# A change to a kernel

A Trainium2 kernel in Tile. Each change is traced through the code before it is run; then its result is given, and at the end why.

## The inputs

From the reference program:

~~~python
D_MODEL = 1024
BATCH = 1
SEQ = 256
DEPTH = 1
CHUNK = 64
Q_BLOCK = 128
EPS = 1e-6
MLSTM_HEADS = 4
MLSTM_HD = D_MODEL // MLSTM_HEADS
MLSTM_W = MLSTM_HEADS * MLSTM_HD
CONV_K = 4
DIFF_HEADS = 8
DIFF_HD = D_MODEL // (2 * DIFF_HEADS)
DIFF_W = DIFF_HEADS * 2 * DIFF_HD
RET_HEADS = 4
RET_HD = D_MODEL // RET_HEADS
RET_W = RET_HEADS * RET_HD
FFN_HIDDEN = -(-8 * D_MODEL // (3 * 256)) * 256
IN_SIZES = (MLSTM_W, MLSTM_W, MLSTM_W, MLSTM_W, MLSTM_HEADS, MLSTM_HEADS,
            DIFF_W, DIFF_W, DIFF_W,
            RET_W, RET_W, RET_W, RET_W,
            3 * D_MODEL)
N_IN = sum(IN_SIZES)
DEPTH_2 = 2
GRID_W = 64
CTX_LEN = 256
N_MIXERS = 2
N_A = (DEPTH_2 + 1) // 2
N_B = DEPTH_2 // 2
D_MIX = D_MODEL
CHUNK_2 = 128
CM_GROUPS = 8
CM_GROUP_DIM = D_MIX // CM_GROUPS
SSM_GROUP = 16
SSM_GROUPS = D_MIX // SSM_GROUP
SSM_STATE = 64
PEER_HEADS = 8
PEER_KEYS = 128
PEER_EXPERTS = PEER_KEYS * PEER_KEYS
PEER_TOPK = 16
PEER_DKEY = 512
PEER_DHALF = PEER_DKEY // 2
def setup_inputs(seed=0):
    out = dict(first_inputs(seed))
    for name, value in second_inputs(seed + 1).items():
        if name != "x":
            out[name + "_2"] = value
    return out
def setup_inputs(seed=0):
    import zlib
    import numpy as np
    out = dict(_drawn_inputs(seed))
    spreads = {}
    factors = {'ctx_2': 64.0,
     'c_ctx_2': 64.0,
     'ada_b_2': 4.336,
     'norm1_g_2': 8.0,
     'norm2_g_2': 8.0,
     'final_g_2': 7.388,
     'cm_ln_g_2': 8.0,
     'cm_ln_b_2': 8.0,
     'cm_b_s_2': 8.0,
     'ssm_lam_re_2': 64.0,
     'ssm_lam_im_2': 44.328,
     'ssm_log_step_2': 56.384,
     'ssm_b_re_2': 64.0,
     'ssm_b_im_2': 64.0,
     'ssm_c_re_2': 64.0,
     'ssm_c_im_2': 64.0,
     'peer_w_q_2': 5.151,
     'peer_keys_2': 5.132,
     'peer_u_2': 5.716,
     'peer_v_2': 5.097}
    for name, (base, spread) in spreads.items():
        noise = np.random.default_rng([zlib.crc32(name.encode()), seed]).standard_normal(out[name].shape)
        drawn = base * np.exp(spread * noise) if base else spread * noise
        out[name] = __import__('jax').numpy.asarray(drawn.astype(out[name].dtype))
    for name, factor in factors.items():
        out[name] = (out[name] * factor).astype(out[name].dtype)
    return out
~~~

## The kernel

This version passes the check below. Parts that the changes do not touch are left out, as marked.

~~~python
import math
from contextlib import ExitStack
import numpy as np
import concourse.bass as bass
import concourse.tile as tile
from concourse import bacc, mybir
from concourse._compat import with_exitstack
from concourse.bass_utils import run_bass_kernel_spmd
F32 = mybir.dt.float32
F32R = mybir.dt.float32r
I32 = mybir.dt.int32
U32 = mybir.dt.uint32
AF = mybir.ActivationFunctionType
ALU = mybir.AluOpType
AX = mybir.AxisListType
P = 128
S = 256
D = 1024
KD = 8
NT = 2
EPS = 1e-6
BIG = 3.0e38
FH = 22
LOW = 10**7
SPLB = 3
POOL1 = (1, 4, 7, 10, 13)
ACT1 = (2, 6, 11)
EVAC_V = ()
GAT = 3
UNITS = 12
CAND = [(0, 1, 16), (1, 1, 8), (2, 2, 5), (4, 4, 3), (8, 8, 1)]
NCAND = sum(r * n for _, r, n in CAND)
class Weights:
    def __init__(self, c, src, n, size=4096):
        self.per = n // 2
        self.tiles = []
        self.n = 2048 // self.per
        for h in range(2):
            lo, hi = h * 2048, min(size, (h + 1) * 2048)
            if lo >= hi:
                break
            t = c.wp.tile([P, 2048], F32, tag="w", name="w")
            c.nc.sync.dma_start(t[:, : hi - lo], src[:, lo:hi])
            self.tiles.append(t)
    def __getitem__(self, i):
        j = i % self.per
        return self.tiles[i // self.per][:, j * self.n : (j + 1) * self.n]
    def rows(self, i, n):
        j = i % self.per
        return self.tiles[i // self.per][:, j * self.n : (j + n) * self.n]
class Ctx:
    def __init__(self, tc, I, pools):
        self.tc = tc
        self.nc = tc.nc
        self.I = I
        self.__dict__.update(pools)
        self.flip = 0
        self.lo_turn = 0
        self.lo_pool = 0.0
    def clone(self, **pools):
        c = Ctx(self.tc, self.I, {})
        c.__dict__.update(self.__dict__)
        c.__dict__.update(pools)
        return c
    def low(self):
        return self.tc.high_priority(-LOW)
    def ps(self, pool=None):
        return (pool or self.psum).tile([P, 512], F32, tag="b", name="psb")
    def w(self, src, n, size=4096):
        return Weights(self, src, n, size)
    def half(self):
        return self.tmp.tile([P, 512], F32, tag="half", name="half")
    def setup(self):
        nc, I, pers = self.nc, self.I, self.pers
        def load(name, shape):
            t = pers.tile(shape, F32, name=name)
            nc.scalar.dma_start(t, I[name])
            return t
        cv = pers.tile([P, KD, 2], F32, name="cvec")
        nc.sync.dma_start(cv, I["cvec"])
        self.sc = pers.tile([P, KD, 2], F32, name="sc")
        nc.scalar.activation(self.sc, cv, AF.Silu)
        self.sc4 = pers.tile([P, KD, 4], F32R, name="sc4")
# ... lines 84 to 110 left out
    def rstd(self, ss, n, width):
        nc = self.nc
        r = self.sm.tile([P, width], F32, tag=f"rstd{width}", name="rstd")
        nc.vector.tensor_scalar(r, ss, 1.0 / n, EPS, ALU.mult, ALU.add)
        nc.scalar.activation(r, r, AF.Sqrt)
        nc.vector.reciprocal(r, r)
        return r
    def sumsq(self, parts):
        nc = self.nc
        ss = self.sm.tile([P, NT, 2], F32, tag="ss", name="ss")
        for t in range(NT):
            for cc in range(2):
                nc.scalar.activation(self.half(), parts[t][cc], AF.Square, accum_out=ss[:, t, cc : cc + 1])
        s1 = self.sm.tile([P, NT], F32, tag="s1", name="s1")
        nc.vector.tensor_tensor(s1, ss[:, :, 0], ss[:, :, 1], ALU.add)
        return s1
# ... lines 127 to 146 left out
    def rows_scaled(self, src, r, t, cc):
        xh = self.half()
        sv = src[:, t, cc * 512 : (cc + 1) * 512]
        self.flip ^= 1
        if self.flip:
            self.nc.scalar.mul(xh, sv, r[:, t : t + 1])
        else:
            self.nc.vector.tensor_scalar(xh, sv, r[:, t : t + 1], None, ALU.mult)
        return xh
# ... lines 156 to 173 left out
    def norm_h3(self, pool, src, scale, bias=None, perm=False):
        hh, hl = (pool.tile([P, KD, S], F32R, tag=f"hs{j}", name=f"hs{j}") for j in range(2))
        def put(t, cc, full):
            o = (slice(None), slice(4 * cc, 4 * cc + 4), slice(t * P, (t + 1) * P))
            self.nc.scalar.copy(hh[o], full)
            self.nc.vector.tensor_tensor(hl[o], full, hh[o].bitcast(F32), ALU.subtract)
        self.norm_feat(src, scale, bias, put, perm)
        return hh, hl
    def transpose_h3(self, pool, src, tags, scale=None):
        nc = self.nc
        hh, hl = (pool.tile([P, KD, S], F32R, tag=t, name=t) for t in tags)
# ... lines 185 to 201 left out
    def split(self, src, pool=None, tag="sp", n=1024, bufs=SPLB):
        nc = self.nc
        pool = pool or self.spl
        hi = pool.tile([P, n], F32R, tag=tag + "h", name=tag + "h", bufs=bufs)
        lo = pool.tile([P, n], F32R, tag=tag + "l", name=tag + "l", bufs=bufs)
# ... lines 207 to 214 left out
    def mm_tok(self, ps, w, hT, t):
        for k in range(KD):
            self.nc.tensor.matmul(ps, hT[:, k, t * P : (t + 1) * P], w[k], start=k == 0, stop=k == KD - 1)
# ... lines 218 to 232 left out
    def mm3_feat(self, ps, block, h3):
        hh, hl = h3
        mm = self.nc.tensor.matmul
        wh, wl = self.split(block)
        for k in range(KD):
            ks = slice(k * P, (k + 1) * P)
            mm(ps, wh[:, ks], hh[:, k, :], start=k == 0, stop=False)
            mm(ps, wh[:, ks], hl[:, k, :], start=False, stop=False)
            mm(ps, wl[:, ks], hh[:, k, :], start=False, stop=k == KD - 1)
    def bcast_row(self, pool, src, n, tag):
        t = pool.tile([P, n], F32, tag=tag, name=tag)
        self.nc.scalar.dma_start(t, src.partition_broadcast(P))
        return t
def first_norm(c, x, pool):
    g = pool.tile([P, 4, KD], F32, name="gains")
    c.nc.scalar.dma_start(g, c.I["norm_gains_t"])
    return g, c.norm_h3(pool, x, g[:, 0, :])
def first_block(c, x, g, h3, hp, fill):
    nc, I = c.nc, c.I
    tc = c.tc
    with ExitStack() as ctx:
        b1 = ctx.enter_context(tc.tile_pool(name="b1", bufs=1))
        conv = b1.tile([P, 16, 4], F32, name="conv")
        nc.scalar.dma_start(conv, I["conv_t"])
        wg = b1.tile([P, KD, 8], F32, name="wg")
        nc.scalar.dma_start(wg, I["w_gate"])
        gbi = b1.tile([4, 1], F32, name="gbi")
        gbf = b1.tile([4, 1], F32, name="gbf")
        nc.scalar.dma_start(gbi, I["gate_bias"][0])
        nc.scalar.dma_start(gbf, I["gate_bias"][1])
        y = b1.tile([P, NT, D], F32, name="y")
        def gates(branch):
            sgs = []
            for cc in range(2):
                gs = c.mm3_tok(c.w(I["w_in_t"][10 + 2 * branch + cc], KD), h3, c.psum2)
                for t in range(NT):
                    sg = b1.tile([P, 512], F32, tag="sg", name="sg", bufs=4)
                    nc.scalar.activation(sg, gs[t], AF.Sigmoid)
                    sgs.append(sg)
            return sgs
        def gated(branch, sgs, o3, first):
            for cc in range(2):
                os_ = c.mm3_tok(c.w(I["w_branch_t"][branch, cc], KD), o3)
                for t in range(NT):
                    sg, po = sgs[cc * 2 + t], os_[t]
                    ys = y[:, t, cc * 512 : (cc + 1) * 512]
                    if first:
                        nc.vector.tensor_tensor(ys, sg, po, ALU.mult)
                    else:
                        nc.vector.tensor_tensor(sg, sg, po, ALU.mult)
                        nc.vector.tensor_tensor(ys, ys, sg, ALU.add)
        def tok_out(i, dst, func=None):
            for cc in range(2):
                outs = c.mm3_tok(c.w(I["w_in_t"][i + cc], KD), h3)
                for t in range(NT):
                    dst(t, cc, outs[t])
        def feat_out(i, dst):
            for cc in range(2):
                wt = c.w(I["w_in_f"][i + cc], 4)
                for f in range(4):
                    ps = c.ps()[:, :S]
                    c.mm3_feat(ps, wt[f], h3)
                    dst(cc * 4 + f, ps)
        sgs = gates(0)
        with tc.tile_pool(name="ml", bufs=1) as ml:
            pg = c.ps()
            pf = c.ps()
            wgs = c.split(wg.rearrange("p k j -> p (k j)"), ml, "wg", 64, 1)
            wgh, wgl = (w.rearrange("p (k j) -> p k j", k=KD) for w in wgs)
            for js, o in ((slice(0, 4), pg[:4, :S]), (slice(4, 8), pf[:4, :S])):
                for k in range(KD):
                    nc.tensor.matmul(o, wgh[:, k, js], h3[0][:, k, :], start=k == 0, stop=False)
                    nc.tensor.matmul(o, wgh[:, k, js], h3[1][:, k, :], start=False, stop=False)
                    nc.tensor.matmul(o, wgl[:, k, js], h3[0][:, k, :], start=False, stop=k == KD - 1)
            gi = ml.tile([4, S], F32, name="gi")
            zf = ml.tile([4, S], F32, name="zf")
            nc.vector.tensor_scalar(gi, pg[:4, :S], gbi, None, ALU.add)
            nc.vector.tensor_scalar(zf, pf[:4, :S], gbf, None, ALU.add)
            az = ml.tile([4, S], F32, tag="az", name="az")
# ... lines 312 to 314 left out
            lf = ml.tile([4, S], F32, name="lf")
            nc.vector.scalar_tensor_tensor(lf, zf, 0.0, az, ALU.min, ALU.subtract)
            ones = ml.tile([4, S], F32, name="ones4")
# ... lines 318 to 331 left out
            gt = ml.tile([P, NT, 2, 4], F32, name="gt")
            nc.vector.tensor_copy(gt.rearrange("p t a h -> p (t a h)"), pt[:, : NT * 8])
            causal = ml.tile([P, P], F32, name="causal")
            nc.scalar.dma_start(causal, I["causal"])
            qk = [ml.tile([P, KD, S], F32, tag=f"mqk{j}", name=f"mqk{j}") for j in range(2)]
            for j in range(2):
                def conv_silu(f, ps, j=j):
                    wv = conv[:, j * 8 + f, :]
                    a = ml.tile([P, S], F32, tag="cv", name="cv", bufs=2)
                    nc.vector.tensor_scalar(a, ps, wv[:, 3:4], None, ALU.mult)
                    for s in range(1, 4):
                        nc.vector.scalar_tensor_tensor(
                            a[:, s:], ps[:, : S - s], wv[:, 3 - s : 4 - s], a[:, s:], ALU.mult, ALU.add
                        )
                    nc.scalar.activation(qk[j][:, f, :], a, AF.Silu)
                feat_out(2 * j, conv_silu)
            v = ml.tile([P, NT, 4, 260], F32, name="mv")
            nc.vector.memset(v[:, :, :, 256:260], 1.0)
            def put_v(t, cc, ps):
                c.evac(v[:, t, 2 * cc : 2 * cc + 2, :256], ps.rearrange("p (h e) -> p h e", h=2))
            tok_out(0, put_v)
            so = ml.tile([P, NT, D], F32, name="so")
            tok_out(2, lambda t, cc, ps: nc.scalar.activation(so[:, t, cc * 512 : (cc + 1) * 512], ps, AF.Sigmoid))
            num = y
            den = ml.tile([P, NT, 4], F32, name="den")
            ssq = ml.tile([P, NT, 4], F32, name="ssq")
            for h in range(4):
                pm = c.ps()
                nc.tensor.matmul(pm[:, :S], c.ident[:4, h : h + 1].to_broadcast([4, P]), mu, start=True, stop=True)
                sw = ml.tile([P, NT, S], F32, tag="sw", name="sw", bufs=2)
                for st in range(NT):
                    t0 = st * P
                    n = S - t0
                    e = ml.tile([P, S], F32, tag="ew", name="ew", bufs=2)
# ... lines 366 to 387 left out
            dn = ml.tile([P, NT, 4], F32, name="dn")
# ... lines 389 to 402 left out
        with tc.tile_pool(name="rt", bufs=1) as rt:
            qT = rt.tile([P, KD, S], F32, tag="rq", name="rq")
            kT = rt.tile([P, KD, S], F32, tag="rk", name="rk")
            feat_out(8, lambda f, ps: c.evac(qT[:, f, :], ps))
            feat_out(10, lambda f, ps: c.evac(kT[:, f, :], ps))
            v = rt.tile([P, NT, D], F32, name="rv")
            tok_out(6, lambda t, cc, ps: c.evac(v[:, t, cc * 512 : (cc + 1) * 512], ps))
            so = rt.tile([P, NT, D], F32, name="rso")
            tok_out(8, lambda t, cc, ps: nc.scalar.activation(so[:, t, cc * 512 : (cc + 1) * 512], ps, AF.Silu))
            ssq = rt.tile([P, NT, 4], F32, name="rssq")
            num = rt.tile([P, NT, D], F32, name="rnum")
            for h in range(4):
                sw = rt.tile([P, NT, S], F32, tag="rsw", name="rsw", bufs=2)
                decay = rt.tile([P, S], F32, tag="decay", name="decay", bufs=2)
# ... lines 417 to 444 left out
        with ExitStack() as dctx:
            df0 = dctx.enter_context(tc.tile_pool(name="df0", bufs=1))
            df = df0
            sub = df.tile([P, 1], F32, name="sub")
            nc.scalar.dma_start(sub, I["diff_subln_t"])
            ls = df.tile([P, 2], F32, name="ls")
            nlam = df.tile([P, 1], F32, name="nlam")
            LAM_INIT = 0.8 - 0.6 * math.exp(-0.3 * 0)
            with tc.tile_pool(name="lm", bufs=1) as lm:
                lmb = lm.tile([P, 4, 64], F32, name="lmb")
                nc.scalar.dma_start(lmb, I["diff_lambda"].partition_broadcast(P))
                pr = lm.tile([P, 2, 64], F32, name="pr")
# ... lines 457 to 461 left out
            df = dctx.enter_context(tc.tile_pool(name="df", bufs=1))
            dist = df.tile([P, 384], F32, name="dist")
            nc.scalar.dma_start(dist, I["diff_dist"])
            qT = df.tile([P, KD, S], F32, tag="dq", name="dq")
            kT = df.tile([P, KD, S], F32, tag="dk", name="dk")
            feat_out(4, lambda f, ps: c.evac(qT[:, f, :], ps))
            feat_out(6, lambda f, ps: c.evac(kT[:, f, :], ps))
            v = df.tile([P, NT, D], F32, name="dv")
            tok_out(4, lambda t, cc, ps: c.evac(v[:, t, cc * 512 : (cc + 1) * 512], ps))
            ssq = df.tile([P, NT, 8], F32, name="dssq")
            num = df.tile([P, NT, D], F32, name="dnum")
            for h in range(8):
                slope = 2.0 ** (-8.0 * (h + 1.0) / 8)
                s = df.tile([P, 2, 384], F32, tag="ds", name="ds", bufs=2)
# ... lines 476 to 484 left out
                mx = c.sm.tile([P, NT, 2], F32, tag="mx", name="mx")
                sm = c.sm.tile([P, NT, 2], F32, tag="smx", name="smx")
# ... lines 487 to 497 left out
                a = df.tile([P, 384], F32, tag="da", name="da", bufs=2)
# ... lines 499 to 505 left out
                aT = df.tile([P, 384], F32, tag="daT", name="daT", bufs=2)
# ... lines 507 to 527 left out
        ob = ctx.enter_context(tc.tile_pool(name="ob", bufs=1))
        gb = ob.tile([P, 2, D], F32, name="gb")
        for j in range(2):
            nc.scalar.dma_start(gb[:, j, :], I["norm_gains"][2 * j + 1 : 2 * j + 2, :].partition_broadcast(P))
        def add_norm(acc, j):
            r = c.rstd(c.sumsq(acc), D, NT)
            for t in range(NT):
                for cc in range(2):
                    cs = slice(cc * 512, (cc + 1) * 512)
                    tt = c.half()
                    nc.vector.scalar_tensor_tensor(tt, acc[t][cc], r[:, t : t + 1], gb[:, j, cs], ALU.mult, ALU.mult)
                    nc.vector.tensor_tensor(x[:, t, cs], x[:, t, cs], tt, ALU.add)
# ... lines 540 to 545 left out
        add_norm(acc, 0)
        h3 = c.norm_h3(hp, x, g[:, 2, :])
        acc = [[c.ps() for _ in range(2)] for _ in range(NT)]
        fh = {}
        SKEW = 1
        with tc.tile_pool(name="ff", bufs=1) as fp:
            for i in range(FH + SKEW):
                if i < FH:
                    if i % 2 == 0:
                        wi = c.w(I["w_ffn_in_f"][i // 2], 4)
                    ps = c.ps(c.psum2)
                    for a in range(2):
                        c.mm3_feat(ps[:, a * S : (a + 1) * S], wi[2 * (i % 2) + a], h3)
                    sl = fp.tile([P, S], F32, tag="fg", name="fg", bufs=2)
# ... lines 560 to 570 left out
def acc_mm(c, acc, a3, b3, first, last):
    for t in range(NT):
        ts_ = slice(t * P, (t + 1) * P)
        for j, (a, b) in enumerate(((a3[0], b3[0]), (a3[0], b3[1]), (a3[1], b3[0]))):
            for cc in range(2):
                c.nc.tensor.matmul(
                    acc[t][cc], a[:, ts_], b[:, cc * 512 : (cc + 1) * 512],
                    start=first and j == 0, stop=last and j == 2,
                )
def modulation(c, layer, modT, chunks, parts=False):
    nc, I = c.nc, c.I
    n = 4 if parts else 2
    for ch in chunks:
        wt = c.w(I["ada_w_t"][layer, ch], KD)
        ps = c.ps()
        if parts:
            for k2 in range(KD // 2):
                for j, w in enumerate(c.split(wt.rows(2 * k2, 2))):
                    for kk in range(2):
                        k = 2 * k2 + kk
                        nc.tensor.matmul(
                            ps[:4, :], c.sc4[:, k, :], w[:, kk * 512 : (kk + 1) * 512],
                            start=k == 0 and j == 0, stop=k == KD - 1 and j == 1,
                        )
        else:
            for k in range(KD):
                nc.tensor.matmul(ps[:2, :], c.sc[:, k, :], wt[k], start=k == 0, stop=k == KD - 1)
        row = c.half()[:n, :]
        c.evac(row, ps[:n, :], eng=None if parts else "a")
        pt = c.ps()
        for b in range(4):
            nc.tensor.transpose(pt[:, b * n : (b + 1) * n], row[:, b * P : (b + 1) * P], c.ident[:n, :n])
        m = modT[:, ch * 4 : ch * 4 + 4, :]
        bias = c.adab[:, layer, ch * 4 : ch * 4 + 4]
        pv = pt[:, : 4 * n].rearrange("p (b j) -> p b j", b=4)
        if parts:
            nc.vector.tensor_tensor(m, pv[:, :, 0:4:2], bias.unsqueeze(2).to_broadcast([P, 4, 2]), ALU.add)
            nc.vector.tensor_tensor(m, m, pv[:, :, 1:4:2], ALU.add)
        else:
            for b in range(4):
                c.evac(m[:, b, :], pv[:, b, :], bias=bias[:, b : b + 1], eng="a")
def norm_scale(c, modT, j, which, gain):
    a = c.pers.tile([P, KD], F32, tag="nscale", name="nscale", bufs=4)
    i = 1 if which == 0 else 4
    c.nc.vector.scalar_tensor_tensor(a, modT[:, i * 8 : i * 8 + 8, j], 1.0, gain, ALU.add, ALU.mult)
    i -= 1
    return a, modT[:, i * 8 : i * 8 + 8, j]
def gate_bcast(c, modT, j, which, pool, tag="gate"):
    nc = c.nc
    i = 2 if which == 0 else 5
    g = pool.tile([P, D], F32, tag=tag, name="gate", bufs=1)
    for half in range(2):
        ps = c.ps()
        for b in range(4):
            col = modT[:, i * 8 + half * 4 + b, j : j + 1].to_broadcast([P, P])
            nc.tensor.matmul(ps[:, b * P : (b + 1) * P], col, c.ident, start=True, stop=True)
        c.evac(g[:, half * 512 : (half + 1) * 512], ps)
    return g
def gated_add(c, x, gate, t, cc, val):
    nc = c.nc
    cs = slice(cc * 512, (cc + 1) * 512)
    tt = c.half()
    nc.vector.tensor_tensor(tt, val, gate[:, cs], ALU.mult)
    nc.vector.tensor_tensor(x[:, t, cs], x[:, t, cs], tt, ALU.add)
def chunk_mixer(c, hp, h3, x, gate):
    nc, I = c.nc, c.I
    with c.tc.tile_pool(name="cm", bufs=1) as cm:
        lng = c.bcast_row(cm, I["cm_ln"][0:1, :], D, "lng")
        lnb = c.bcast_row(cm, I["cm_ln"][1:2, :], D, "lnb")
        ws = cm.tile([P, 8, P], F32, name="ws")
        nc.scalar.dma_start(ws, I["cm_w_s_t"])
        bs = cm.tile([P, 8], F32, name="bs")
        nc.scalar.dma_start(bs, I["cm_b_s_t"])
        u = cm.tile([P, NT, D], F32, name="cu")
        v = cm.tile([P, NT, D], F32, name="cv")
# ... lines 646 to 650 left out
        mv = cm.tile([P, NT, 2], F32, name="cmv")
        r = cm.tile([P, NT], F32, name="cmr")
        for t in range(NT):
            st = c.sm.tile([P, 2, 6], F32, tag="bn", name="bn")
# ... lines 655 to 679 left out
        for cc in range(2):
            outs = c.mm3_tok(c.w(I["cm_w_out_t"][cc], KD), u3)
            for t in range(NT):
                gated_add(c, x, gate, t, cc, outs[t])
def fuse_keys(c, layer, pool):
    nc, I = c.nc, c.I
    md = c.dram.tile([4, P, 4096], F32, name=f"wqk{layer}")
    for h in range(8):
        wt = c.w(I["wq_t"][layer, h], 2)
        dst = md[h // 2].rearrange("p (k j m) -> p k j m", k=KD, j=4)
        for a in range(2):
            ks = pool.tile([P, 2, P], F32, tag="ks", name="ks", bufs=2)
            nc.sync.dma_start(ks, I["keys_t"][layer, h, :, a])
            st = pool.tile([P, KD, P], F32, tag="mst", name="mst", bufs=1)
            wv = wt[a].rearrange("p (t d) -> p t d", t=2)
            for k4 in range(2):
                ps = c.ps()
                for b in range(4):
                    k = 4 * k4 + b
                    for kt in range(2):
                        nc.tensor.matmul(
                            ps[:, b * P : (b + 1) * P], wv[:, kt, k * P : (k + 1) * P], ks[:, kt, :],
                            start=kt == 0, stop=kt == 1,
                        )
                nc.scalar.copy(st[:, 4 * k4 : 4 * k4 + 4, :], ps.rearrange("p (b m) -> p b m", b=4))
            nc.scalar.dma_start(dst[:, :, 2 * (h % 2) + a, :], st)
    return md
def peer_route(c, md, h3, pool, side=None):
    nc, I = c.nc, c.I
    ids = pool.tile([P, NT, P], F32, tag="pids", name="pids")
    gts = pool.tile([P, NT, P], F32, tag="pgts", name="pgts")
    with c.tc.tile_pool(name="rt", bufs=2, side=side) as rp:
        for hp in range(4):
            outs = c.mm3_tok(c.w(md[hp], KD), h3)
            v16 = rp.tile([P, 2, 4, 16], F32, tag="v16", name="v16")
            i16 = rp.tile([P, 2, 4, 16], U32, tag="i16", name="i16")
# ... lines 716 to 723 left out
            cand = rp.tile([P, 4, NCAND], F32, tag="cand", name="cand")
            cid = rp.tile([P, 4, NCAND], F32, tag="cid", name="cid")
# ... lines 726 to 735 left out
            top = rp.tile([P, 4, 16], F32, tag="top", name="top")
            ti = rp.tile([P, 4, 16], U32, tag="ti", name="ti")
# ... lines 738 to 741 left out
            for b in range(4):
                eq = rp.tile([P, 16, NCAND], F32, tag="eq", name="eq")
# ... lines 744 to 750 left out
            ex = rp.tile([P, 4, 16], F32, tag="ex", name="ex")
            nc.vector.tensor_tensor(ex, top, top[:, :, 0:1].to_broadcast([P, 4, 16]), ALU.subtract)
            nc.scalar.activation(ex, ex, AF.Exp)
            sm = rp.tile([P, 4], F32, tag="gsum", name="gsum")
# ... lines 755 to 762 left out
def top16(c, s, v, i, pool, n):
    nc = c.nc
    s2 = pool.tile([P, P], F32, tag="s2", name="s2")
    nc.vector.max(v[:, 0:8], s)
    nc.vector.match_replace(s2[:, :n], v[:, 0:8], s, -BIG)
    nc.vector.max_index(i[:, 0:8], v[:, 0:8], s)
    nc.vector.max(v[:, 8:16], s2[:, :n])
    nc.vector.max_index(i[:, 8:16], v[:, 8:16], s2[:, :n])
def peer_sparse(c, h, idx, gts, x, gate, sp, units, more):
    nc, I = c.nc, c.I
    act = sp.tile([P, NT, P], F32, name="act")
    def gather(tab, t, s):
        gt = sp.tile([P, D], F32, tag="gat", name="gat", bufs=GAT)
        nc.gpsimd.indirect_dma_start(
            out=gt, out_offset=None, in_=tab, in_offset=bass.IndirectOffsetOnAxis(ap=idx[:, t, s : s + 1], axis=0)
        )
        return gt
    for t in range(NT):
        acc = sp.tile([P, D], F32, tag="pacc", name="pacc")
        nc.vector.memset(acc, 0.0)
        for hd in range(8):
# ... lines 784 to 795 left out
            for s in range(hd * 16, hd * 16 + 16):
                gt = gather(I["peer_v_rows"], t, s)
                nc.vector.scalar_tensor_tensor(acc, gt, act[:, t, s : s + 1], acc, ALU.mult, ALU.add)
        g = gate(sp, "gat_g")
        for cc in range(2):
            gated_add(c, x, g, t, cc, acc[:, cc * 512 : (cc + 1) * 512])
GQ = 8
NQ = P // GQ
RES = 2
NB = 16
def peer_dense(c, layer, h3, md, x, gate, hp, fill=None, between=None, ahead=0):
    nc, I = c.nc, c.I
    tc = c.tc
    with ExitStack() as ctx:
        pg = ctx.enter_context(tc.tile_pool(name="pg", bufs=1))
        c.lo_pool = 0.5
        gt = pg.tile([P, RES, NB, GQ, 16], F32, name="gq")
        spill = c.dram.tile([NQ - RES, P, NB, GQ * 16], F32, name=f"gspill{layer}")
        sl = pg.tile([P, 4, S], F32, name="slots")
        pd = ctx.enter_context(tc.tile_pool(name="pd", bufs=1))
        with tc.tile_pool(name="pi", bufs=1) as pi:
            ids, gts = peer_route(c, md, h3, pi)
            with tc.tile_pool(name="pk", bufs=1) as pk:
                ii = pk.tile([P, NT, P], I32, name="ii")
                nc.vector.tensor_copy(ii, ids)
                k12 = pk.tile([P, 2, NT, P], I32, name="k12")
                nc.vector.tensor_scalar(k12[:, 0], ii, 7, None, ALU.logical_shift_right)
                nc.vector.tensor_scalar(k12[:, 1], ii, 127, None, ALU.bitwise_and)
                kf = pk.tile([P, 2, NT, P], F32, name="kf")
# ... lines 825 to 833 left out
        po2 = ctx.enter_context(tc.tile_pool(name="po2", bufs=2))
        with tc.tile_pool(name="pr", bufs=1) as pr:
            for nb in range(NB):
                stg = pr.tile([P, NQ - RES, GQ, 16], F32, tag="gstg", name="gstg", bufs=2)
                for n4 in range(4):
                    ps = c.ps()
                    n0 = nb * 16 + n4 * 4
                    o2 = po2.tile([P, 4, P], F32, tag="o2", name="o2")
# ... lines 842 to 845 left out
                    for i in range(4):
                        n = n0 + i
                        o1 = pr.tile([P, P], F32, tag="o1", name="o1", bufs=6)
# ... lines 849 to 866 left out
        if between is not None:
            between(po2.tile([P, 4, P], F32, tag="o2", name="o2"))
        acc = [[c.ps() for _ in range(2)] for _ in range(NT)]
        NBLK = P
        SKEW = 2
        wsp = {}
        A = {}
        def up(k):
            nonlocal ub
            if k % 4 == 0:
                ub = c.w(I["peer_u_t"][layer, k // 4], 4)
            ps = c.ps(c.psum2)[:, :S]
            c.mm3_feat(ps, ub[k % 4], h3)
            w = pd.tile([P, S], F32, tag="pw", name="pw", bufs=2 + ahead)
            nc.scalar.activation(w, ps, AF.Gelu_apprx_tanh)
            A[k] = w
        def mid(k):
            q = k // GQ
            G = gt[:, q % RES]
            if k % GQ == 0 and q >= RES:
                nc.sync.dma_start(G, spill[q - RES].rearrange("p b (k n) -> p b k n", k=GQ))
            w = A.pop(k)
            wv = w.rearrange("p (b n) -> p b n", b=NB)
            nc.vector.tensor_tensor(wv, wv, G[:, :, k % GQ, :], ALU.mult)
            wsp[k] = c.split(w, pd, "ws", S, SKEW + 1)
        def down(k):
            nonlocal vb
            if k % 4 == 0:
                vb = c.w(I["peer_v_t"][layer, k // 4], 4)
            acc_mm(c, acc, wsp.pop(k), c.split(vb[k % 4]), k == 0, k == NBLK - 1)
# ... lines 897 to 899 left out
                up(k)
            if 0 <= k - ahead < NBLK:
                mid(k - ahead)
            if k - ahead - SKEW >= 0:
                down(k - ahead - SKEW)
        g = gate(pg)
        for t in range(NT):
            for cc in range(2):
                gated_add(c, x, g, t, cc, acc[t][cc])
TWO_PI = 2.0 * math.pi
CW1 = 6.28125
# ... lines 911 to 914 left out
MAGIC = 12582912.0
NP = 4
NS = 32 // NP
def ssm_build(c, pool, sb):
    nc, I, tc = c.nc, c.I, c.tc
    A1 = pool.tile([P, 32, 2, 2], F32, name="A1")
    A2 = pool.tile([P, 32, 2, 2], F32, name="A2")
    md = c.dram.tile([NS // 2, P, NP * 1024], F32, name="ssm_m")
    gd = c.dram.tile([NS, P, NP * 512], F32, name="ssm_g")
    td = c.dram.tile([P, 4096], F32, name="ssm_t")
    eng = nc.gpsimd
    W = 64
    par = sb.tile([P, 3, W], F32, name="par")
    nc.scalar.dma_start(par, I["ssm_par"])
    lr, li = par[:, 0], par[:, 1]
    dsk = sb.tile([P, 32], F32, name="dsk")
    nc.scalar.dma_start(dsk, I["ssm_d_t"])
    def small(name):
        return sb.tile([P, W], F32, name=name)
    def tt(o, a, bb, op):
        eng.tensor_tensor(o, a, bb, op)
    step, mag, phi, k, r, t1, t2 = (small(f"s{i}") for i in range(7))
    xi = sb.tile([P, W], I32, name="xi")
    def exp(o, x, n, q):
# ... lines 939 to 950 left out
        nc.vector.tensor_tensor(o, o, xi.bitcast(F32), ALU.mult)
    exp(step, par[:, 2], t1, t2)
    tt(mag, lr, step, ALU.mult)
    nc.vector.tensor_copy(phi, mag)
    exp(mag, phi, t1, t2)
    tt(phi, li, step, ALU.mult)
    nc.vector.tensor_scalar(k, phi, 1.0 / TWO_PI, MAGIC, ALU.mult, ALU.add)
# ... lines 958 to 967 left out
    pw = sb.tile([P, 5, 2, W], F32, name="pw")
# ... lines 969 to 972 left out
    cr, ci = small("cr"), small("ci")
    tt(t1, lr, lr, ALU.mult)
    tt(t2, li, li, ALU.mult)
    tt(den, t1, t2, ALU.add)
    nc.vector.reciprocal(den, den)
    nc.vector.tensor_scalar(am1, ar, -1.0, None, ALU.add)
    tt(t1, am1, lr, ALU.mult)
    tt(t2, ai, li, ALU.mult)
    tt(cr, t1, t2, ALU.add)
    tt(cr, cr, den, ALU.mult)
    tt(t1, ai, lr, ALU.mult)
    tt(t2, am1, li, ALU.mult)
    tt(ci, t1, t2, ALU.subtract)
    tt(ci, ci, den, ALU.mult)
    def cmul(ore, oim, xr, xi, yr, yi, w1, w2):
        tt(w1, xr, yr, ALU.mult)
        tt(w2, xi, yi, ALU.mult)
        tt(ore, w1, w2, ALU.subtract)
        tt(w1, xr, yi, ALU.mult)
        tt(w2, xi, yr, ALU.mult)
        tt(oim, w1, w2, ALU.add)
    for n in (2, 3, 4):
        cmul(pw[:, n, 0], pw[:, n, 1], pw[:, n - 1, 0], pw[:, n - 1, 1], ar, ai, t1, t2)
    for j in range(2):
        src = pw[:, 4, j].rearrange("p (d q) -> p q d", d=2)
# ... lines 998 to 1003 left out
    mt = sb.tile([P, NP, 2, 2, 4, 2, 16], F32, name="mt")
    gb = sb.tile([P, NP, 2, 2, 5, 2, 16], F32, name="gb")
# ... lines 1006 to 1008 left out
    for q in range(NS):
        b = sb.tile([P, 2, 2, NP, 16], F32, tag="sbb", name="sbb", bufs=2)
        cc_ = sb.tile([P, 2, 2, NP, 16], F32, tag="scc", name="scc", bufs=2)
        nc.scalar.dma_start(b, I["ssm_b_t"][q])
        nc.scalar.dma_start(cc_, I["ssm_c_t"][q])
        def bc(v):
            v = v.rearrange("p (d q) -> p d q", d=2)[:, :, q * NP : (q + 1) * NP]
            return v.unsqueeze(3).to_broadcast(shp)
        w1 = sb.tile(shp, F32, tag="w1", name="w1", bufs=2)
        w2 = sb.tile(shp, F32, tag="w2", name="w2", bufs=2)
        cur = None
        for n in range(4):
            nx = sb.tile([P, 2, 2, NP, 16], F32, tag="pb", name="pb", bufs=2)
            if n == 0:
                cmul(nx[:, 0], nx[:, 1], bc(cr), bc(ci), b[:, 0], b[:, 1], w1, w2)
            else:
                cmul(nx[:, 0], nx[:, 1], cur[:, 0], cur[:, 1], bc(ar), bc(ai), w1, w2)
            cur = nx
            for d in range(2):
                ti = 3 - n if d == 0 else n
                for g2 in range(2):
                    hp = slice(g2 * 64, g2 * 64 + 64)
                    for ri in range(2):
                        c.evac(mt[hp, :, d, ri, ti, g2, :], cur[hp, ri, d], eng="a")
        cur = None
        for n in range(5):
            nx = sb.tile([P, 2, 2, NP, 16], F32, tag="pb", name="pb", bufs=2)
# ... lines 1036 to 1038 left out
            else:
                cmul(nx[:, 0], nx[:, 1], cur[:, 0], cur[:, 1], bc(ar), bc(ai), w1, w2)
            cur = nx
            for d in range(2):
                bi = n if d == 0 else 4 - n
                for g2 in range(2):
                    hp = slice(g2 * 64, g2 * 64 + 64)
                    nc.scalar.copy(gb[hp, :, d, 0, bi, g2, :], cur[hp, 0, d])
                    nc.scalar.mul(gb[hp, :, d, 1, bi, g2, :], cur[hp, 1, d], -1.0)
        ms = sb.tile([P, NP, 4, P], F32, tag="ms", name="ms", bufs=2)
        ts_ = sb.tile([P, NP, 4, 32], F32, tag="ts", name="ts")
# ... lines 1050 to 1067 left out
        rep = sb.tile([P, NP, 2, 2, 4, 32], F32, tag="ms", name="rep", bufs=2)
# ... lines 1069 to 1099 left out
    return A1, A2, md, gd, td
def ssm_inject(c, uT, Sx, mats):
    for q in range(16):
        m = mats(q).rearrange("p (a j m) -> p a j m", a=2, j=4)
        ps = c.ps()
        for a in range(2):
            for j in range(4):
                c.nc.tensor.matmul(
                    ps[:, (a * 4 + j) * 64 : (a * 4 + j + 1) * 64], m[:, a, j, :], uT[:, 2 * q + a, :], start=True, stop=True
                )
        c.evac(Sx[:, 2 * q : 2 * q + 2].rearrange("p a d r j -> p (a d r j)"), ps, eng="a")
def _view(t, off, dims):
    ap = list(t.ap)
    return bass.AP(t.tensor, t.offset + off, [list(ap[0])] + [list(d) for d in dims])
def at_step(t, f, b):
    return _view(t, f, [[256, 32], [128 + b - f, 2], [64, 2]])
def at_step_swapped(t, f, b):
    return _view(t, f + 64, [[256, 32], [128 + b - f, 2], [-64, 2]])
def _steps(nc, A, cur, swapped, s, out, t1, t2):
    tt = nc.vector.tensor_tensor
    hs = [slice(0, 16), slice(16, 32)]
    for h in hs:
        tt(t1[:, h], A[0][:, h], cur[:, h], ALU.mult)
    tt(t2, A[1], swapped, ALU.mult)
    for h in hs:
        tt(t1[:, h], t1[:, h], s[:, h], ALU.add)
    for h in hs:
        tt(out[:, h], t1[:, h], t2[:, h], ALU.add)
def ssm_scan_x(c, mats, Sx, H):
    for i in range(63):
        t1 = c.sm.tile([P, 32, 2, 2], F32, tag="st1", name="st1", bufs=2)
        t2 = c.sm.tile([P, 32, 2, 2], F32, tag="st2", name="st2", bufs=2)
        b = 63 - i
        _steps(
            c.nc, mats[:2], at_step(H, i, b), at_step_swapped(H, i, b), at_step(Sx, i, b), at_step(H, i + 1, b - 1), t1, t2
        )
def ssm_scan_ctx(c, pool, mats, Sx, last):
    nc = c.nc
    cur = None
    for i in range(64):
        s = at_step(Sx, i, 63 - i)
        out = last if i == 63 else pool.tile([P, 32, 2, 2], F32, tag="sst", name="sst", bufs=2)
        if i == 0:
            nc.vector.tensor_copy(out, s)
        else:
            t1 = pool.tile([P, 32, 2, 2], F32, tag="st1", name="st1", bufs=2)
            t2 = pool.tile([P, 32, 2, 2], F32, tag="st2", name="st2", bufs=2)
            _steps(nc, mats[:2], cur, _view(cur, 1, [[4, 32], [2, 2], [-1, 2]]), s, out, t1, t2)
        cur = out
def ssm_ctx(c, mats, modT, ctx, last, pool):
    nc, I = c.nc, c.I
    a, b = norm_scale(c, modT, 1, 0, c.ng[:, 1, 0, :])
    hT = pool.tile([P, KD, S], F32, tag="big", name="chT")
    c.norm_feat(
        ctx, a, b, lambda t, cc, f: c.evac(hT[:, 4 * cc : 4 * cc + 4, t * P : (t + 1) * P], f, eng="a"), perm=True
    )
    uT = pool.tile([P, 32, 64], F32, name="cuT")
    def load(src):
        w = pool.tile([P, 1024], F32, tag="cw", name="cw", bufs=2)
        nc.sync.dma_start(w, src)
        return w
    for cc in range(2):
        for t in range(NT):
            ps = c.ps()
            for k in range(KD):
                if k % 2 == 0:
                    w = load(I["ssm_w_in_t"][cc][:, k * 512 : (k + 2) * 512])
                nc.tensor.matmul(
                    ps, hT[:, k, t * P : (t + 1) * P], w[:, (k % 2) * 512 : (k % 2 + 1) * 512],
                    start=k == 0, stop=k == KD - 1,
                )
            u = c.half()
            c.evac(u, ps, eng="a")
            nc.vector.transpose(uT[:, cc * 16 : (cc + 1) * 16, t * 32 : (t + 1) * 32], u)
    Sx = pool.tile([P, 32, 2, 2, 64], F32, tag="big", name="cSx")
    ssm_inject(c, uT, Sx, lambda q: load(mats[2][q // 4][:, (q % 4) * 1024 : (q % 4 + 1) * 1024]))
    ssm_scan_ctx(c, pool, mats, Sx, last)
def ssm_mixer(c, mats, modT, x, last, fill, gate):
    nc, I = c.nc, c.I
    with ExitStack() as out:
        sx = out.enter_context(c.tc.tile_pool(name="sx", bufs=1))
        uT = sx.tile([P, 32, 64], F32, name="suT")
        with c.tc.tile_pool(name="sn", bufs=1) as sn:
            a, b = norm_scale(c, modT, 0, 0, c.ng[:, 1, 0, :])
            h3 = c.norm_h3(sn, x, a, b, perm=True)
            for cc in range(2):
                outs = c.mm3_tok(c.w(I["ssm_w_in_t"][cc], KD), h3)
# ... lines 1187 to 1190 left out
        sz = out.enter_context(c.tc.tile_pool(name="sz", bufs=1, side="right"))
        with c.tc.tile_pool(name="sy", bufs=1) as sy:
            Sx = sy.tile([P, 32, 2, 2, 64], F32, name="Sx")
            wm = {}
            def minj(q):
                if q % 4 == 0:
                    wm[0] = c.w(mats[2][q // 4], 4)
                return wm[0][q % 4]
            ssm_inject(c, uT, Sx, minj)
            H = sz.tile([P, 32, 2, 2, 64], F32, name="Hx")
            y = sz.tile([64, 4, D], F32, name="sy")
            nc.vector.tensor_copy(at_step(H, 0, 63), last)
            fill()
            ssm_scan_x(c, mats, Sx, H)
            yv = y.rearrange("p t (q m) -> p q t m", m=32)
            tm = c.w(mats[4], 32)
            for q in range(NS):
                ps = c.ps()
                gm = c.w(mats[3][q], 2, NP * 512).tiles[0].rearrange("p (a j m) -> p a j m", a=NP, j=4)
                for a in range(NP):
                    pr = q * NP + a
# ... lines 1212 to 1218 left out
        with c.tc.tile_pool(name="so", bufs=1) as so:
            y3 = [so.tile([P, KD, S], F32R, name=f"y3{j}") for j in range(2)]
            for k2 in range(KD // 2):
# ... lines 1222 to 1228 left out
                for kk in range(2):
# ... lines 1230 to 1232 left out
                    nc.vector.tensor_tensor(o[1], i, o[0].bitcast(F32), ALU.subtract)
            g = gate(so)
            for cc in range(2):
                pg = c.mm3_tok(c.w(I["ssm_w_out_t"][2 + cc], KD), y3)
                sgs = []
                for t in range(NT):
                    sg = so.tile([P, 512], F32, tag="ssg", name="ssg", bufs=2)
                    nc.scalar.activation(sg, pg[t], AF.Sigmoid)
                    sgs.append(sg)
                pv = c.mm3_tok(c.w(I["ssm_w_out_t"][cc], KD), y3)
# ... lines 1243 to 1246 left out
def tile_block(ctx: ExitStack, tc: tile.TileContext, I, out):
    nc = tc.nc
    pool = lambda name, bufs, **k: ctx.enter_context(tc.tile_pool(name=name, bufs=bufs, **k))
    pers = pool("pers", 1)
    PS = bass.MemoryType.PSUM
    c = Ctx(
        tc, I,
        dict(
            pers=pers, wp=pool("wp", 5), sm=pool("sm", 4), tmp=pool("tmp", 4), spl=pool("spl", 1),
            psum=pool("ps", 5, space=PS), psum2=pool("ps2", 2, space=PS),
            dram=pool("dram", 1, space=bass.MemoryType.DRAM),
        ),
    )
    c.setup()
    x = pers.tile([P, NT, D], F32, name="x")
    nc.scalar.dma_start(x, I["x"].rearrange("(t p) d -> p t d", p=P))
    xc = pers.tile([P, NT, D], F32, name="xc")
    nc.scalar.dma_start(xc, I["ctx"].rearrange("(t p) d -> p t d", p=P))
    last = pers.tile([P, 32, 2, 2], F32, name="last")
    bg = c.clone(psum=pool("ps3", 1, space=PS), tmp=pool("tmp2", 1))
    mod0, mod1 = (pers.tile([P, 48, 2], F32, name=f"mod{i}") for i in range(2))
    modulation(c, 0, mod0, range(12), True)
    with tc.tile_pool(name="sb", bufs=1, side="right") as sb:
        with c.low():
            mats = ssm_build(bg.clone(psum=c.psum2), pers, sb)
        with tc.tile_pool(name="c0", bufs=1) as p:
            a, b = norm_scale(c, mod0, 1, 0, c.ng[:, 0, 0, :])
            chunk_mixer(c, p, c.norm_h3(p, xc, a, b), xc, gate_bcast(c, mod0, 1, 0, p))
        lside = ExitStack()
        b0 = lside.enter_context(tc.tile_pool(name="b0", bufs=1))
        gains, x3 = first_norm(c, x, b0)
        with tc.tile_pool(name="fk", bufs=1) as p:
            md0 = fuse_keys(c, 0, p)
    rside = ExitStack()
    sp = rside.enter_context(tc.tile_pool(name="sp", bufs=1, side="right"))
    idx = sp.tile([P, NT, P], I32, name="idx")
    gts = sp.tile([P, NT, P], F32, name="gts")
    h = sp.tile([P, NT, D], F32, name="htok")
    with tc.tile_pool(name="c1", bufs=1, side="right") as p:
        a, b = norm_scale(c, mod0, 1, 1, c.ng[:, 0, 1, :])
        h3 = [p.tile([P, KD, S], F32R, name=f"hs{j}") for j in range(2)]
        def put(t, cc, full):
            o = (slice(None), slice(4 * cc, 4 * cc + 4), slice(t * P, (t + 1) * P))
            nc.scalar.copy(h3[0][o], full)
            nc.vector.tensor_tensor(h3[1][o], full, h3[0][o].bitcast(F32), ALU.subtract)
            ps = c.ps()
            for k in range(4):
                nc.tensor.transpose(ps[:, k * P : (k + 1) * P], full[:, k, :], c.ident)
            c.evac(h[:, t, cc * 512 : (cc + 1) * 512], ps)
        c.norm_feat(xc, a, b, put)
        ids, g0 = peer_route(c, md0, h3, p, "right")
        nc.vector.tensor_copy(idx, ids)
        nc.vector.tensor_copy(gts, g0)
    idx_later = []
    sparse = peer_sparse(
        bg, h, idx, gts, xc, lambda pl, tag: gate_bcast(bg, mod0, 1, 1, pl, tag), sp, UNITS, lambda: idx_later[0]
    )
    with c.low():
# ... lines 1305 to 1307 left out
    def mod_later():
        modulation(c.clone(psum=c.psum2), 1, mod1, range(4))
    first_block(c, x, gains, x3, b0, mod_later)
    lside.close()
# ... lines 1312 to 1318 left out
    with tc.tile_pool(name="x0", bufs=1) as p:
        a, b = norm_scale(c, mod0, 0, 0, c.ng[:, 0, 0, :])
        chunk_mixer(c, p, c.norm_h3(p, x, a, b), x, gate_bcast(c, mod0, 0, 0, p))
    c.lo_pool = 0.5
    def ssm_c(room):
        i = room.bitcast(I32).rearrange("p a b -> p (a b)")[:, : NT * P].rearrange("p (t s) -> p t s", t=NT)
        nc.vector.tensor_copy(i, idx)
        idx_later.append(i)
        with c.low():
            for _ in sparse:
                pass
        rside.close()
        sc = rside.enter_context(tc.tile_pool(name="sc", bufs=1, side="right"))
        ssm_ctx(bg.clone(tmp=sc), mats, mod1, xc, last, sc)
    def keys_later():
        p = rside.enter_context(tc.tile_pool(name="fk", bufs=1, side="right"))
        later["md1"] = fuse_keys(c.clone(psum=c.psum2), 1, p)
    with tc.tile_pool(name="x1", bufs=1) as p:
        a, b = norm_scale(c, mod0, 0, 1, c.ng[:, 0, 1, :])
        peer_dense(c, 0, c.norm_h3(p, x, a, b), md0, x, lambda pl: gate_bcast(c, mod0, 0, 1, pl), p, keys_later, ssm_c, 3)
    rside.close()
    ssm_mixer(
        c, mats, mod1, x, last, lambda: modulation(c.clone(psum=c.psum2), 1, mod1, range(4, 12)),
        lambda p: gate_bcast(c, mod1, 0, 0, p),
    )
    md1 = later["md1"]
    with tc.tile_pool(name="x3", bufs=1) as p:
        a, b = norm_scale(c, mod1, 0, 1, c.ng[:, 1, 1, :])
        peer_dense(c, 1, c.norm_h3(p, x, a, b), md1, x, lambda pl: gate_bcast(c, mod1, 0, 1, pl), p, None, None, 40)
    with tc.tile_pool(name="fin", bufs=1) as p:
        fg = c.bcast_row(p, I["final_g"], D, "fg")
        r = c.rstd(c.sumsq([[x[:, t, cc * 512 : (cc + 1) * 512] for cc in range(2)] for t in range(NT)]), D, NT)
        ov = out.rearrange("(t p) d -> p t d", p=P)
        for t in range(NT):
            o = p.tile([P, D], F32, tag="o", name="o", bufs=2)
            nc.vector.scalar_tensor_tensor(o, x[:, t, :], r[:, t : t + 1], fg, ALU.mult, ALU.mult)
            nc.sync.dma_start(ov[:, t, :], o)
def kernel(**inputs):
    inputs = {k: np.asarray(v) for k, v in inputs.items()}
    arrays = {**constants(), **first_layout(inputs), **second_layout(inputs)}
    nc = bacc.Bacc("TRN2", target_bir_lowering=False, num_devices=1)
    I = {
        k: nc.dram_tensor(k, v.shape, mybir.dt.from_np(v.dtype), kind="ExternalInput").ap() for k, v in arrays.items()
    }
    out = nc.dram_tensor("out", (S, D), F32, kind="ExternalOutput").ap()
    with tile.TileContext(nc, schedule_with_timeline_sim=True) as tc:
        tile_block(tc, I, out)
    r = run_bass_kernel_spmd(nc, [arrays], core_ids=[0])
    return np.asarray(r.results[0]["out"]).reshape(1, S, D)
def _kt(w, n=512):
    K, N = w.shape
    a = w.reshape(K // P, P, N // n, n).transpose(2, 1, 0, 3)
    return np.ascontiguousarray(a.reshape(N // n, P, (K // P) * n))
def _fk(w):
    K, N = w.shape
    a = w.reshape(KD, P, N // 512, 4, P).transpose(2, 1, 3, 0, 4)
    return np.ascontiguousarray(a.reshape(N // 512, P, 4096))
def _by_pairs(v):
    return np.ascontiguousarray(v.reshape(P, 2, 2, NS, NP, 16).transpose(3, 0, 1, 2, 4, 5))
def _vec(v):
    a = np.asarray(v)
    a = a.reshape(a.shape[:-1] + (-1, P))
    return np.ascontiguousarray(np.moveaxis(a, -1, 0))
def constants():
# ... lines 1383 to 1402 left out
    c["iota128"] = np.tile(np.arange(P, dtype=f), (P, 1))
    c["pos"] = pos_embed()
    return c
def pos_embed():
    f = np.float32
    def sincos(pos, dim):
        omega = f(1.0) / (f(10000.0) ** (np.arange(dim // 2, dtype=f) / f(dim // 2)))
        ang = (pos[:, None] * omega[None, :]).astype(f)
        return np.concatenate([np.sin(ang), np.cos(ang)], axis=-1)
    r = np.repeat(np.arange(S // 64, dtype=f), 64)
    col = np.tile(np.arange(64, dtype=f), S // 64)
    return np.concatenate([sincos(r, D // 2), sincos(col, D // 2)], axis=-1).astype(f)
def second_layout(i):
# ... lines 1416 to 1438 left out
    def gp(a):
        a = a.reshape((2, 32, 2, 64) + a.shape[3:])
        a = np.moveaxis(a, (2, 3), (0, 1))
        return a.reshape((P,) + a.shape[2:])
# ... lines 1443 to 1450 left out
    o["ssm_d_t"] = np.tile(j["ssm_d"][0].reshape(32, 32).T, (4, 1))
# ... lines 1452 to 1478 left out
~~~

## The check

Each version is built for the chip and then run in the instruction-level simulator with its race detector on. The run must end, and the outputs must be finite and agree with the reference within bounds. A version can fail by a data race, a semaphore race, a deadlock, NaN or inf, wrong values, a read of memory that it has not written, or a refusal by the build. The simulator fills memory that was never written with NaN and refuses most reads of bytes that still belong to an earlier tile. Tile gives a tile its slot at its first write; tiles of one tag take their slots in the order in which the code first writes them, while other ready work may be reordered; a deadlock over slots is found when the kernel is built.

## Change 1, to the kernel above

~~~diff
--- before.py
+++ after.py
@@ -902,7 +902,7 @@
                 mid(k - ahead)
             if k - ahead - SKEW >= 0:
                 down(k - ahead - SKEW)
-        g = gate(pg)
+        g = gate(c.clone(psum=c.psum2), pg)
         for t in range(NT):
             for cc in range(2):
                 gated_add(c, x, g, t, cc, acc[t][cc])
@@ -1144,7 +1144,10 @@
         else:
             t1 = pool.tile([P, 32, 2, 2], F32, tag="st1", name="st1", bufs=2)
             t2 = pool.tile([P, 32, 2, 2], F32, tag="st2", name="st2", bufs=2)
-            _steps(nc, mats[:2], cur, _view(cur, 1, [[4, 32], [2, 2], [-1, 2]]), s, out, t1, t2)
+            nc.vector.tensor_tensor(t1, mats[0], cur, ALU.mult)
+            nc.vector.tensor_tensor(t2, mats[1], _view(cur, 1, [[4, 32], [2, 2], [-1, 2]]), ALU.mult)
+            nc.vector.tensor_tensor(t1, t1, s, ALU.add)
+            nc.vector.tensor_tensor(out, t1, t2, ALU.add)
         cur = out
 def ssm_ctx(c, mats, modT, ctx, last, pool):
     nc, I = c.nc, c.I
@@ -1253,7 +1256,7 @@
         tc, I,
         dict(
             pers=pers, wp=pool("wp", 5), sm=pool("sm", 4), tmp=pool("tmp", 4), spl=pool("spl", 1),
-            psum=pool("ps", 5, space=PS), psum2=pool("ps2", 2, space=PS),
+            psum=pool("ps", 4, space=PS), psum2=pool("ps2", 2, space=PS),
             dram=pool("dram", 1, space=bass.MemoryType.DRAM),
         ),
     )
@@ -1263,7 +1266,7 @@
     xc = pers.tile([P, NT, D], F32, name="xc")
     nc.scalar.dma_start(xc, I["ctx"].rearrange("(t p) d -> p t d", p=P))
     last = pers.tile([P, 32, 2, 2], F32, name="last")
-    bg = c.clone(psum=pool("ps3", 1, space=PS), tmp=pool("tmp2", 1))
+    bg = c.clone(psum=pool("ps3", 2, space=PS), tmp=pool("tmp2", 1))
     mod0, mod1 = (pers.tile([P, 48, 2], F32, name=f"mod{i}") for i in range(2))
     modulation(c, 0, mod0, range(12), True)
     with tc.tile_pool(name="sb", bufs=1, side="right") as sb:
@@ -1335,7 +1338,7 @@
         later["md1"] = fuse_keys(c.clone(psum=c.psum2), 1, p)
     with tc.tile_pool(name="x1", bufs=1) as p:
         a, b = norm_scale(c, mod0, 0, 1, c.ng[:, 0, 1, :])
-        peer_dense(c, 0, c.norm_h3(p, x, a, b), md0, x, lambda pl: gate_bcast(c, mod0, 0, 1, pl), p, keys_later, ssm_c, 3)
+        peer_dense(c, 0, c.norm_h3(p, x, a, b), md0, x, lambda c, pl: gate_bcast(c, mod0, 0, 1, pl), p, keys_later, ssm_c, 3)
     rside.close()
     ssm_mixer(
         c, mats, mod1, x, last, lambda: modulation(c.clone(psum=c.psum2), 1, mod1, range(4, 12)),
@@ -1344,7 +1347,7 @@
     md1 = later["md1"]
     with tc.tile_pool(name="x3", bufs=1) as p:
         a, b = norm_scale(c, mod1, 0, 1, c.ng[:, 1, 1, :])
-        peer_dense(c, 1, c.norm_h3(p, x, a, b), md1, x, lambda pl: gate_bcast(c, mod1, 0, 1, pl), p, None, None, 40)
+        peer_dense(c, 1, c.norm_h3(p, x, a, b), md1, x, lambda c, pl: gate_bcast(c, mod1, 0, 1, pl), p, None, None, 40)
     with tc.tile_pool(name="fin", bufs=1) as p:
         fg = c.bcast_row(p, I["final_g"], D, "fg")
         r = c.rstd(c.sumsq([[x[:, t, cc * 512 : (cc + 1) * 512] for cc in range(2)] for t in range(NT)]), D, NT)
~~~

### Trace

**Step 1. The hunks in order.**
- Hunk 1, `peer_dense`: `g = gate(pg)` becomes `g = gate(c.clone(psum=c.psum2), pg)`. The callback's arity and the PSUM pool of two tiles alter; SBUF tag `gate` in `pg` stays.
- Hunk 2, `ssm_scan_ctx`: the `_steps` call becomes four full-width `tensor_tensor` instructions on `t1`, `t2`, `s`, `out`.
- Hunk 3, `tile_block`: pool `ps`, tag `b`, goes from 5 slots to 4.
- Hunk 4: pool `ps3` goes from 1 slot to 2.
- Hunks 5 and 6: both `peer_dense` lambdas take `c, pl`, for `mod0` and `mod1`.

**Step 2. PSUM total.** Each `ps()` tile is [P, 512] F32, 2048 bytes, one bank. Before: 5 + 2 + 1 = 8 banks. After: 4 + 2 + 2 = 8. The Trainium skill's PSUM page gives 8 banks per partition, so the pools fit exactly, and `PS` appears in no other printed pool. No SBUF tile changes size. Space closes.

**Step 3. Arity of the gates.** `peer_dense` has two printed call sites, and both now pass `lambda c, pl: gate_bcast(c, mod.., 0, 1, pl)`. The printed call gives the clone, then `pg`. Inside the lambda, `c` is the parameter, so `c.ps()` in `gate_bcast` draws from `psum2`. `ssm_mixer` keeps `lambda p:` with `g = gate(so)`; `peer_sparse` keeps `lambda pl, tag:` with `gate(sp, "gat_g")`. Neither is touched. `clone` builds `Ctx(self.tc, self.I, {})` and copies `__dict__`, so `nc`, `ident` and `lo_pool` are there. The body of `evac` is left out; it is already called on clones, as in `modulation(c.clone(psum=c.psum2), ...)`, and its attributes come from the copied dictionary.

**Step 4. Does the end of `peer_dense` deadlock with 4 slots?** `acc = [[c.ps() for _ in range(2)] for _ in range(NT)]` takes 4 tiles. The first `down(0)` writes them, with `start=first and j == 0`, and they hold all 4 slots of `ps` until `gated_add(..., acc[t][cc])`.
- k = 0: `up` takes `c.ps(c.psum2)`; `mid` takes none; `down` uses only `acc`.
- k = 64: the same, one `psum2` tile per `up`, freed by the Gelu activation into `pw`.
- Block 127: the last `down` uses `acc`, with `last` true. Then the gate runs.

In the gate, half 0 takes one `psum2` tile, four matmuls write columns 0–127, 128–255, 256–383, 384–511, and `c.evac(g[:, 0:512], ps)` frees it. Half 1 does the same. Neither waits on `acc`. Had the gate stayed in `ps`, its tile would need a fifth slot while the readers of `acc` wait for `g`; the new argument removes exactly that cycle.

**Step 5. Can the gate's `psum2` tiles wait on something that waits on them?** Tiles ahead in that tag are the `up` tiles and those of the fill. `keys_later` runs `fuse_keys(c.clone(psum=c.psum2), 1, p)`, whose tiles are freed by `nc.scalar.copy(st[...], ...)`. The sparse work uses `bg`'s pool, `idx`, `gts`, `xc` and `mod0`; nothing there reads `g` or the updated `x`. Its gate is `gate_bcast(bg, mod0, 1, 1, ...)`, in `ps3`. The place where the fill is called is left out, but its tiles do not depend on the later gate. No cycle is seen.

**Step 6. Other users of `ps`, counted against 4.**
- `modulation`: `ps`, then `pt`; at most 2.
- `gate_bcast`, `fuse_keys`, `ssm_inject`: one tile per trip, each evacuated before the next is required; two can overlap.
- Gates of the mLSTM: `pg` and `pf` together, and a printed reader `pt[:, : NT * 8]` for a third; 3 at most if no other sits in the hidden lines.
- `feat_out`: one. `tok_out`: `mm3_tok` returns `outs[t]` for t = 0, 1; two.
- `gated`: two outputs per `cc`, consumed in the `t` loop.
- mLSTM head: `pm` is live over the `st` loop; the rest is in lines left out, as are the retention and differential heads, so their counts cannot be formed.
- `add_norm(acc, 0)`: `acc[t][cc]` is 4 tiles, read by `sumsq` and again by `scalar_tensor_tensor`. `rstd` and `half` are SBUF, so exactly 4 suffice. Production of this `acc` is left out.
- FFN: the next `acc` takes 4, while `ps = c.ps(c.psum2)` serves the up part. `h3 = c.norm_h3(...)` stands before it, and its transposes come earlier in code order. `mod_later` also draws from `psum2`.
- `put` in `c1`: one `ps` beside whatever `norm_feat` holds.
- `ssm_mixer`: `pg` two tiles, read by Sigmoid into `sgs`; then `pv` two. Four even if all overlapped.

No printed group exceeds 4.

**Step 7. Does `between` meet the held accumulators?** `between(...)` stands before `acc`. `ssm_c` uses `bg` for `sparse` and `bg.clone(tmp=sc)` for `ssm_ctx`. These stay in `ps3`, which now has 2 slots: tile n and n+1 can be live while tile n is evacuated. A second slot only relaxes the wait of each `c.ps()` there. The two banks belong to distinct tiles, so a matmul into one and a ScalarE read of the other are in different banks, which the PSUM page allows.

**Step 8. The context scan.** Shapes: `t1`, `t2`, `mats[0]`, `mats[1]`, `cur` are [P, 32, 2, 2]. `s` is `_view(t, f, [[256, 32], [128 + b - f, 2], [64, 2]])`.
- i = 0: `tensor_copy(out, s)` only.
- i = 1: f = 1, b = 62, middle step 189. t1 = A1·cur; t2 = A2·swapped cur; t1 += s; out = t1 + t2. The old halves 0–15 and 16–31 made the same 32 rows in the same arithmetic order.
- i = 32: b = 31, middle step 127; largest offset 32 + 31·256 + 127 + 64 = 8159, inside 8192.
- i = 63: b = 0, middle step 65; offset 63 + 7936 + 65 + 64 = 8128; `out = last`.

Does an in-place hazard arise? `out` is another `sst` slot than `cur` (bufs=2), so the swapped read never overlaps the write. `t1 + s` into `t1` reads and writes the same pattern element by element. The i+1 output reuses the slot of i−1, whose readers ended with step i.

Same-engine read after write: the VectorE page warns that its DRAIN does not protect it. With halves there was an instruction between some pairs; now `t1 += s` is followed directly by `out`. The tiles are Tile's, which tracks the RAW on `t1` and emits the wait, so the lost spacing matters only for time.

**Step 9. Legality.** All four instructions are VectorE, with SBUF F32 operands starting at partition 0, one partition dim and three free dims. The −1 step view already went whole into `tt(t2, A[1], swapped, ...)`. `s` at full 32 rows has the form that `tensor_copy(out, s)` uses at i = 0. Quadrants are equal, so the two-input hang clause is not met.

**Step 10. Weighing.** The riskiest item is four `acc` tiles filling a four-slot pool; it is closed by `gate(c.clone(psum=c.psum2), pg)` together with `c.ps(c.psum2)` in `up` and the FFN. What remains is a hidden head section that might hold five `ps` tiles, which would be a build-time deadlock; nothing printed shows one. The forecast is a pass.

Verdict before the run: it passes the check (chance of passing: 88 in 100).

### Result

The version passed the check.

## Why change 1 passed

A near version deadlocked:

~~~text
DeadlockException: Deadlock detected!
Tile psb_24130 (needed by I-24131, InstMatmult from kernel.py::626) is waiting for a slot of tag 'b' of pool 'ps' (bufs=4); all of that tag's slots are held by psb_17199, psb_17200, psb_17201, psb_17202.
Tile w_24445 (needed by I-24446, InstDMACopy from kernel.py::43) is waiting for a slot of tag 'w' (without tag= or offset=, a tile's tag is its name) of pool 'wp' (bufs=5); all of that tag's slots are held by w_24243, w_24317, w_24319, w_24401, w_24403.
[cut]
~~~

From that version to this one:

~~~diff
--- before.py
+++ after.py
@@ -903,5 +903,5 @@
             if k - ahead - SKEW >= 0:
                 down(k - ahead - SKEW)
-        g = gate(pg)
+        g = gate(c.clone(psum=c.psum2), pg)
         for t in range(NT):
             for cc in range(2):
@@ -1339,5 +1339,5 @@
     with tc.tile_pool(name="x1", bufs=1) as p:
         a, b = norm_scale(c, mod0, 0, 1, c.ng[:, 0, 1, :])
-        peer_dense(c, 0, c.norm_h3(p, x, a, b), md0, x, lambda pl: gate_bcast(c, mod0, 0, 1, pl), p, keys_later, ssm_c, 3)
+        peer_dense(c, 0, c.norm_h3(p, x, a, b), md0, x, lambda c, pl: gate_bcast(c, mod0, 0, 1, pl), p, keys_later, ssm_c, 3)
     rside.close()
     ssm_mixer(
@@ -1348,5 +1348,5 @@
     with tc.tile_pool(name="x3", bufs=1) as p:
         a, b = norm_scale(c, mod1, 0, 1, c.ng[:, 1, 1, :])
-        peer_dense(c, 1, c.norm_h3(p, x, a, b), md1, x, lambda pl: gate_bcast(c, mod1, 0, 1, pl), p, None, None, 40)
+        peer_dense(c, 1, c.norm_h3(p, x, a, b), md1, x, lambda c, pl: gate_bcast(c, mod1, 0, 1, pl), p, None, None, 40)
     with tc.tile_pool(name="fin", bufs=1) as p:
         fg = c.bcast_row(p, I["final_g"], D, "fg")
~~~

`peer_dense` creates `acc = [[c.ps() for _ in range(2)] for _ in range(NT)]`, four one-bank tiles. They are held from `down(0)` until `gated_add(c, x, g, t, cc, acc[t][cc])`. With `ps` cut to 4 slots they fill the pool, and those reads need `g`.

In the near version `g = gate(pg)` used the outer `c`, so `ps = c.ps()` in `gate_bcast` asked `ps` for a fifth tile: the gate waits for a slot, and the slots wait for `gated_add`, which waits for the gate. The message shows psb_24130, needed by a matmul, waiting on tag 'b' of 'ps' (bufs=4), held by the consecutive psb_17199 to psb_17202. By the line numbers of the printed code, kernel.py::626 is the matmul in `gate_bcast`, and the lines that differ move only the gate of `peer_dense`, so psb_24130 is that gate's tile. The four holders are not named, but four consecutive tiles of `ps` still held there match `acc`. The stalled `w` tile is likely a consequence.

Here `gate(c.clone(psum=c.psum2), pg)` and `lambda c, pl:` make the gate draw from `psum2`, whose tiles are evacuated without reading `acc` or `g`. With 5 slots, the kernel before the change had one left for the gate. The message reports the wait and the holders; that a slot is reused only after its tile's readers is not stated in it, but fits the wait shown. The banks still total 4 + 2 + 2 = 8, the skill's limit. The four full-width instructions in `ssm_scan_ctx` keep the operands and arithmetic order of `_steps`.

On a chip. No chip run of this version is shown, and a pass in the simulator leaves that open.

The trace in hindsight. The forecast was right. Step 4 decided it: it counted four `acc` tiles against four slots and stated the cycle the near version then showed. Step 3 closed the other half, the parameter `c` shadowing the outer one at both call sites. The offsets of step 8 recount to 8159 and 8128, and the banks to 8. Steps 3, 5 and 6 leaned on left-out lines: the body of `evac`, the call of the fill, and the head sections of `first_block`. The result settles that no hidden section needs a fifth `ps` tile in a way that deadlocks, and that the fill causes no cycle in the build.

To carry over. When a PSUM pool shrinks, count the accumulators held across a loop against the new slots, then check which pool supplies every tile that must be produced before those accumulators are read, including tiles made inside a callback that captures its context.
